# A change to a kernel

A Trainium2 kernel in Tile for eight cores. Each change is traced through the code before it is run; then its result is given, and at the end why.

## The inputs

From the reference program:

~~~python
D_MODEL = 1024
BATCH = 1
SEQ = 512
DEPTH = 1
HEAD_DIM = 64
MOBA_HEADS = 8
NSA_HEADS = 8
NSA_GROUPS = 2
NSA_HPG = NSA_HEADS // NSA_GROUPS
N_HEADS_TOTAL = MOBA_HEADS + NSA_HEADS
MOBA_WIDTH = MOBA_HEADS * HEAD_DIM
NSA_WIDTH = NSA_HEADS * HEAD_DIM
NSA_KV_WIDTH = NSA_GROUPS * HEAD_DIM
MOBA_BLOCK = 256
MOBA_TOPK = 3
CMP_LEN = 32
CMP_STRIDE = 16
CMP_HIDDEN = 256
SEL_BLOCK = 64
SEL_TOPN = 16
WINDOW = 512
NUM_BUCKETS = 32
MAX_DISTANCE = 1024
Q_CHUNK = 64
EPS = 1e-6
NEG = -1e30
BIG = 1e30
SPLIT_SIZES = (MOBA_WIDTH, MOBA_WIDTH, MOBA_WIDTH, MOBA_WIDTH, NSA_WIDTH, NSA_KV_WIDTH, NSA_KV_WIDTH, NSA_KV_WIDTH, NSA_KV_WIDTH, NSA_KV_WIDTH, NSA_KV_WIDTH, 3 * NSA_HEADS, NSA_WIDTH, 2 * D_MODEL)
IN_WIDTH = sum(SPLIT_SIZES)
kernel_name = 'hybrid_moba_nsa_gated_block'
_drawn_inputs = setup_float32
def setup_float32(seed: int = 0) -> dict:
    key = jax.random.key(0)
    ks = jax.random.split(key, 19)
    def normal(k, shape, s):
        return jax.random.normal(k, shape, jnp.float32) * s
    def gain(k, shape):
        return 1.0 + 0.1 * jax.random.normal(k, shape, jnp.float32)
    L = DEPTH
    flat = CMP_LEN * HEAD_DIM
    return {
        'x': normal(ks[0], (BATCH, SEQ, D_MODEL), 1.0),
        'norm_w': gain(ks[1], (L, D_MODEL)),
        'w_in': normal(ks[2], (L, D_MODEL, IN_WIDTH), D_MODEL ** -0.5),
        'q_norm_a': gain(ks[3], (L, HEAD_DIM)),
        'k_norm_a': gain(ks[4], (L, HEAD_DIM)),
        'q_norm_b': gain(ks[5], (L, HEAD_DIM)),
        'k_norm_cmp': gain(ks[6], (L, HEAD_DIM)),
        'k_norm_sel': gain(ks[7], (L, HEAD_DIM)),
        'k_norm_win': gain(ks[8], (L, HEAD_DIM)),
        'cmp_pos_k': normal(ks[9], (L, CMP_LEN, HEAD_DIM), 0.1),
        'cmp_w1_k': normal(ks[10], (L, flat, CMP_HIDDEN), flat ** -0.5),
        'cmp_w2_k': normal(ks[11], (L, CMP_HIDDEN, HEAD_DIM), CMP_HIDDEN ** -0.5),
        'cmp_pos_v': normal(ks[12], (L, CMP_LEN, HEAD_DIM), 0.1),
        'cmp_w1_v': normal(ks[13], (L, flat, CMP_HIDDEN), flat ** -0.5),
        'cmp_w2_v': normal(ks[14], (L, CMP_HIDDEN, HEAD_DIM), CMP_HIDDEN ** -0.5),
        'rel_bias': normal(ks[15], (NUM_BUCKETS, N_HEADS_TOTAL), 0.5),
        'w_branch_a': normal(ks[16], (L, MOBA_WIDTH, D_MODEL), MOBA_WIDTH ** -0.5),
        'w_branch_b': normal(ks[17], (L, NSA_WIDTH, D_MODEL), NSA_WIDTH ** -0.5),
        'w_out': normal(ks[18], (L, D_MODEL, D_MODEL), D_MODEL ** -0.5),
    }
def setup_float32(seed=0):
    import zlib
    import numpy as np
    out = dict(_drawn_inputs(seed))
    spreads = {}
    factors = {'norm_w': 3.103,
     'q_norm_a': 8.0,
     'k_norm_a': 8.0,
     'q_norm_b': 8.0,
     'k_norm_cmp': 8.0,
     'k_norm_sel': 8.0,
     'k_norm_win': 8.0,
     'cmp_pos_k': 8.0,
     'cmp_pos_v': 7.002}
    for name, (base, spread) in spreads.items():
        noise = np.random.default_rng([zlib.crc32(name.encode()), seed]).standard_normal(out[name].shape)
        drawn = base * np.exp(spread * noise) if base else spread * noise
        out[name] = jnp.asarray(drawn.astype(out[name].dtype))
    for name, factor in factors.items():
        out[name] = (out[name] * factor).astype(out[name].dtype)
    return out
def setup_inputs():
    return {k: jnp.asarray(v).astype(jnp.bfloat16) for k, v in setup_float32(0).items()}
~~~

## The kernel

This version passes the check below.

~~~python
import math
import numpy as np
import concourse.bass as bass
from concourse import mybir
from concourse.libnrt import PhysicalAddress, get_dma_mask_from_physical, logical_to_physical_core_id
from concourse.masks import make_identity
BF = mybir.dt.bfloat16
F16 = mybir.dt.float16
F32 = mybir.dt.float32
ALU = mybir.AluOpType
ACTF = mybir.ActivationFunctionType
AX = mybir.AxisListType
GROUPS = [list(range(8))]
EPS = 1e-6
NEG = -1e30
ORDER = """
qk0:T e2:P rsh:P kvs:V rc:P qk1:T sq0:S kvd:V s60:V kv_send:P vz0:T t60:V sq1:S r60:P s61:V t61:V r61:P
parps:T vz1:T qn0:V va1:S sk1:S part:V vd0:V va0:S s81:V th1:S gk:V th0:S vd1:P t81:V qn1:V sk0:S kt0:T
r81:P cw:T th2:S tg0:V zs0:V va3:S qt1:T ke0:V va2:S rb:T qe1:V th3:S loads:V kt1:T cwin:V rbe:S kn1:P
qt0:T zs1:V ch1:T ch0:T ke1:S qe0:V tg1:V s80:V S00:T rv:P S01:T hp0:S nt1:T R00:V hp1:S t80:P R01:V
S02:T hr_send:P E00:S r80:P zt1:T R02:V ne1:S gm1:T c00:V ze1:V E02:S N00:P kn0:V E01:S g0:V c02:V g1:V
N02:P c01:V S20:T S03:T g2:V S23:T gc1:S R20:V nt0:T g3:P R03:V T02:T E20:S N01:P S22:T V02:V gm0:T g4:P
E03:S c20:V R22:V N20:P R23:V gt:S gx1:P E22:S gg:V ne0:V E23:S T01:T c22:V co:T gc0:V T20:T N22:P S10:T
P02:T ck:S V01:S S13:T V20:V c23:V cq:S gx0:P R10:V S21:T P20:T gk1_:S R13:V T00:T T22:T S11:T V00:S
P01:T R21:V V22:S crk:P S12:T vc:P P00:T N23:V gk0_:S zt0:T crp:P R12:V T23:T E21:S g_send:P ckn:P ze0:V
P22:T E12:S V23:V ct:T c21:V c03:V P23:T cke:V E13:S N03:P N21:V cl:T c12:V R11:V T21:T E10:S csc:V N12:P
V21:V T03:T E11:S cmx:V P21:T c10:V c13:V csu:V V03:S N10:P T12:T N13:V c11:V cex:S V12:V T13:T N11:P
crs:V P12:T crc:V V13:S T10:T P03:T crm:V V10:V cnm:V T11:T fa:V cT:T V11:S P13:T cTe:V ya_send:P P11:T
P10:T cP:T fb:V yka:V yb_send:P spin16:T aps1:T aps0:T ykb:V m11:V bps0:T m10:V bps1:T m20:V bps2:T m21:V
bps3:T mT0:V mT1:P m22:V out00:T m23:V mT2:V out01:T mT3:V out02:T out03:T out10:T res0:V out11:T out12:T
out13:T res1:V
"""
def input_shard_spec():
    return {}
def _bucket(dist):
    nf = np.maximum(dist, 16).astype(np.float32)
    large = 16 + (np.log(nf / np.float32(16)) / np.float32(math.log(64)) * np.float32(16)).astype(np.int32)
    return np.where(dist < 16, dist, np.minimum(large, 31))
def _bf16(a):
    import ml_dtypes
    return np.ascontiguousarray(a.astype(ml_dtypes.bfloat16))
def kernel(tc, ins, outs):
    nc = tc.nc
    out = outs[0]
    V, S, P, T = nc.vector, nc.scalar, nc.gpsimd, nc.tensor
    x = ins["x"]
    w_in = ins["w_in"]
    onehot = np.zeros((32, 512), np.float32)
    onehot[_bucket(511 - np.arange(512)), np.arange(512)] = 1.0
    onehot_d = nc.inline_tensor(_bf16(onehot), name="onehot")
    t = np.arange(512)
    cst = np.zeros((128, 128), np.float32)
    cmn = np.where((np.arange(31) * 16 + 31)[None] <= t[:, None], 0.0, NEG).astype(np.float32)
    cst[:, 0:124] = cmn.reshape(4, 128, 31).transpose(1, 0, 2).reshape(128, 124)
    cst[:, 124:128] = (t >= 31).astype(np.float32).reshape(4, 128).T
    cst_d = nc.inline_tensor(cst, name="cst")
    par_np = np.zeros((2, 128, 2), np.float32)
    par_np[0, 0:64] = par_np[1, 64:128] = (0.25, 0.125)
    half_d = nc.inline_tensor(par_np, name="half")
    bias_dram = nc.dram_tensor("bias_scratch", [2, 640], BF)
    with (
        tc.sbuf_pool(name="const", bufs=1) as cp,
        tc.sbuf_pool(name="wts", bufs=1) as wp,
        tc.sbuf_pool(name="act", bufs=1) as ap_,
        tc.sbuf_pool(name="work", bufs=3) as wk,
        tc.sbuf_pool(name="flow", bufs=12) as fl,
        tc.psum_pool(name="mm", bufs=4) as pm,
        tc.psum_pool(name="tp", bufs=2) as pt,
        tc.psum_pool(name="pv", bufs=2) as pv,
        tc.manual_schedule(),
    ):
        xt = ap_.tile([128, 4, 1024], BF, name="xt")
        xr = x[0].rearrange("(k p) c -> p k c", p=128)
        wi = w_in[0].rearrange("(k p) c -> p k c", p=128)
        wkv = wp.tile([128, 8, 128], BF, name="wkv")
        wqk = wp.tile([128, 8, 192], BF, name="wqk")
        wvz = wp.tile([128, 8, 195], BF, name="wvz")
        wgm = wp.tile([128, 8, 256], BF, name="wgm")
        par8 = cp.tile([8, 128], BF, name="par8")
        par = cp.tile([16, 128], BF, name="par")
        nc.sync.dma_start(out=xt[:, 0], in_=xr[:, 0])
        S.dma_start(out=xt[:, 1], in_=xr[:, 1])
        nc.sync.dma_start(out=par8[:], in_=ins["norm_w"][0].rearrange("(k p) -> k p", p=128))
        S.dma_start(out=xt[:, 2], in_=xr[:, 2])
        oh = cp.tile([32, 512], BF, name="oh")
        S.dma_start(out=oh[:], in_=onehot_d[:, :])
        nc.sync.dma_start(out=xt[:, 3], in_=xr[:, 3])
        pid_v = nc.vector.partition_id()
        lv = pid_v % 4
        grp_v = (pid_v // 4) * 4
        fin = ap_.tile([128, 8, 2, 256], BF, name="fin")
        V.memset(fin[:], 0.0)
        mhalf = cp.tile([128, 8], F32, name="mhalf")
        V.memset(mhalf[:], -0.5)
        bsb = cp.tile([2, 640], BF, name="bsb")
        V.memset(bsb[:, 512:640], NEG)
        idb = cp.tile([128, 128], BF, name="idb")
        make_identity(nc, idb[:])
        pid = nc.sync.partition_id()
        nc.sync.dma_start(out=wkv[:], in_=wi[:, :, bass.ds(pid * 128 + 2560, 128)])
        for s, c0 in enumerate((0, 2048, 512)):
            nc.sync.dma_start(out=wqk[:, :, 64 * s : 64 * s + 64], in_=wi[:, :, bass.ds(pid * 64 + c0, 64)])
        pid_p = nc.gpsimd.partition_id()
        relb = cp.tile([32, 2], BF, name="relb")
        rb = ins["rel_bias"].rearrange("b (s h) -> b s h", s=2)
        P.dma_start(out=relb[:], in_=rb[:, :, bass.ds(pid_p, 1)].rearrange("b s h -> b (s h)"))
        kvr = ap_.tile([128, 8, 4, 64], F16, name="kvr")
        hr = ap_.tile([128, 8, 124], F16, name="hr")
        grecv = ap_.tile([128, 8, 2, 64], BF, name="grecv")
        yrecv = ap_.tile([128, 2, 8, 64], BF, name="yrecv")
        all_cm = tc.collective(
            replica_groups=GROUPS, shared_outs=[kvr[:], hr[:], grecv[:], yrecv[:], fin[:]], sems=7
        )
        cc = all_cm.__enter__()
        sem_of = dict(zip(("kv", "hr", "ya", "g", "yb"), cc.sems))
        lj_p = pid_p % 4
        for b, nme in enumerate(("cmp_pos_k", "cmp_pos_v")):
            P.dma_start(out=par[8:16, 64 * b : 64 * b + 64], in_=ins[nme][0, bass.ds(lj_p * 8, 8), :])
        for j, n, nme in (
            (0, 1, "q_norm_a"),
            (1, 3, "q_norm_b"),
            (4, 1, "k_norm_a"),
            (5, 1, "k_norm_sel"),
            (6, 1, "k_norm_win"),
            (7, 1, "k_norm_cmp"),
        ):
            P.dma_start(
                out=par[j : j + n, :].rearrange("o (h d) -> o h d", h=2),
                in_=ins[nme][:, None, :].broadcast_to([n, 2, 64]),
            )
        for s, c0 in enumerate((1024, 1536, 3352)):
            nc.sync.dma_start(out=wvz[:, :, 64 * s : 64 * s + 64], in_=wi[:, :, bass.ds(pid * 64 + c0, 64)])
        nc.sync.dma_start(out=wvz[:, :, 192:195], in_=wi[:, :, bass.ds(pid * 3 + 3328, 3)])
        cstt = cp.tile([128, 128], F32, name="cstt")
        cmask = cstt[:, 0:124].rearrange("p (a b) -> p a b", a=4)
        rowvt = cstt[:, 124:128]
        mk = cp.tile([128, 2], F32, name="mk")
        w1c = wp.tile([128, 8, 256], BF, name="w1c")
        w2c = wp.tile([128, 2, 2, 64], BF, name="w2c")
        ub = cp.tile([128, 2, 512], BF, name="ub")
        wa = wp.tile([128, 4, 1024], BF, name="wa")
        wb = wp.tile([128, 4, 1024], BF, name="wb")
        wout = wp.tile([128, 8, 1024], BF, name="wout")
        xs = wp.tile([128, 512], BF, name="xs")
        hT = ap_.tile([128, 8, 512], F16, name="hT")
        ss = ap_.tile([128, 4], F32, name="ss")
        ms = ap_.tile([128, 4], F32, name="ms")
        rs = ap_.tile([128, 4], F32, name="rs")
        rsh = ap_.tile([128, 4], F32, name="rsh")
        e2 = ap_.tile([128, 4], F32, name="e2")
        nw32 = cp.tile([128, 8], F32, name="nw32")
        idf = cp.tile([128, 128], F16, name="idf")
        def square_dve(i):
            sqj = wk.tile([128, 1024], BF, name="sqj")
            V.tensor_tensor_reduce(sqj[:], xt[:, i], xt[:, i], 1.0, 0.0, ALU.mult, ALU.add, ss[:, i : i + 1])
        def square_act(i):
            sqj = wk.tile([128, 1024], BF, name="sqj")
            S.activation(out=sqj[:], in_=xt[:, i], func=ACTF.Square, accum_out=ss[:, i : i + 1])
        def row_factor(c):
            V.tensor_scalar(ms[:, c], ss[:, c], 1.0 / 1024, EPS, ALU.mult, ALU.add)
            P.tensor_tensor(out=rs[:, c], in0=ms[:, c], in1=mhalf[:, c], op=ALU.pow)
        warm = pv.tile([128, 128], F32, name="pv")
        def warm_up(n):
            for _ in range(n):
                T.matmul(warm[:], lhsT=idb[:], rhs=idb[:], start=True, stop=True)
        warm_up(18)
        square_dve(0)
        square_act(1)
        for i in range(4):
            if i:
                warm_up(4)
            hpa = pm.tile([128, 5, 128], BF, name="mm")
            hpb = pt.tile([128, 3, 128], BF, name="tp")
            for k in range(8):
                T.transpose(hpa[:, k] if k < 5 else hpb[:, k - 5], xt[:, i, 128 * k : 128 * k + 128], idb[:])
            if i == 0:
                nwps = pv.tile([128, 8], BF, name="pv")
                T.transpose(nwps[:], par8[:], idb[0:8, 0:8])
                V.tensor_copy(nw32[:], nwps[:])
            tok = slice(128 * i, 128 * i + 128)
            V.tensor_tensor(
                out=hT[:, 0:5, tok], in0=hpa[:], in1=nw32[:, 0:5, None].broadcast_to([128, 5, 128]), op=ALU.mult
            )
            for k in range(5, 8):
                S.activation(out=hT[:, k, tok], in_=hpb[:, k - 5], func=ACTF.Copy, scale=nw32[:, k : k + 1])
            if i == 1:
                row_factor(slice(0, 2))
        bps = pm.tile([2, 512], F32, name="mm")
        T.matmul(bps[:], lhsT=relb[:], rhs=oh[:], start=True, stop=True)
        square_dve(2)
        square_act(3)
        S.copy(bsb[:, 0:512], bps[:])
        row_factor(slice(2, 4))
        kvps = pv.tile([128, 4, 2, 64], F32, name="pv")
        kvs = ap_.tile([128, 2, 4, 256], F16, name="kvs")
        def send(name, dst, src, shape=None, **pattern):
            recv = sem_of[name]
            inc = cc.remote_dma_broadcast_einops(dst if shape is None else shape, src, remote_sem=recv, **pattern)
            cc.wait_inc(recv, inc, acquire=[dst])
            return cc.last_trigger
        def after(dep, d):
            tc.add_manual_dep(
                d.ins,
                dep.ins.name,
                mybir.DependencyInfo(mybir.DependencyClass.Sync, mybir.DependencyReason.DATA),
                reason="the exchange goes first",
            )
        for i in range(4):
            tok = slice(128 * i, 128 * i + 128)
            for k in range(8):
                T.matmul(kvps[:, i], lhsT=hT[:, k, tok], rhs=wkv[:, k], start=k == 0, stop=k == 7)
        S.copy(idf[:], idb[:])
        for h in range(2):
            nc.sync.dma_start(
                out=ub[:, h],
                in_=bass.AP(bsb.tensor, bsb[h : h + 1, 127:128].offset, [[bsb[:].ap[0][0], 1], [-1, 128], [1, 512]]),
            )
        part = cp.tile([128, 16], F32, name="part")
        posT = part[:, 8:16]
        gk = cp.tile([128, 4], F32, name="gk")
        vall = ap_.tile([128, 4, 2, 64], BF, name="vall")
        zs = ap_.tile([128, 4, 2, 64], F16, name="zs")
        zsT = ap_.tile([128, 2, 512], F16, name="zsT")
        tg = ap_.tile([128, 4, 3], F32, name="tg")
        rv = ap_.tile([128, 4], F32, name="rv")
        qT = ap_.tile([128, 512], F16, name="qT")
        kaT = ap_.tile([64, 512], F16, name="kaT")
        qkn = ap_.tile([128, 4, 3, 64], F16, name="qkn")
        th = ap_.tile([128, 4, 131], F32, name="th")
        sqk = ap_.tile([128, 2, 4, 64], F32, name="sqk")
        s8 = ap_.tile([128, 8], F32, name="s8")
        t8 = ap_.tile([128, 8], F32, name="t8")
        r8 = ap_.tile([128, 8], F32, name="r8")
        kn = ap_.tile([128, 2, 4, 64], F16, name="kn")
        nkT = ap_.tile([128, 2, 512], F16, name="nkT")
        vdup = ap_.tile([128, 2, 4, 2, 64], F16, name="vdup")
        win = ap_.tile([128, 31, 8], F16, name="win")
        hp = ap_.tile([128, 4, 31], F16, name="hp")
        hsum = ap_.tile([128, 2, 124], F32, name="hsum")
        hx = ap_.tile([128, 124], F32, name="hx")
        hu = ap_.tile([128, 124], F32, name="hu")
        hth = ap_.tile([128, 124], F32, name="hth")
        hg = ap_.tile([128, 4, 31], F16, name="hg")
        ckv = ap_.tile([32, 2, 64], F32, name="ckv")
        vcmp = ap_.tile([32, 2, 64], BF, name="vcmp")
        kcs = ap_.tile([32, 64], F32, name="kcs")
        ssk = ap_.tile([32, 1], F32, name="ssk")
        rk = ap_.tile([32, 2], F32, name="rk")
        kcn = ap_.tile([32, 64], F16, name="kcn")
        kcT = ap_.tile([128, 32], F16, name="kcT")
        sc = ap_.tile([128, 4, 31], F32, name="sc")
        mc = ap_.tile([128, 4], F32, name="mc")
        pc = ap_.tile([128, 4, 31], BF, name="pc")
        pcT = ap_.tile([32, 4, 128], BF, name="pcT")
        rsum = ap_.tile([128, 4, 4], F32, name="rsum")
        rinv = ap_.tile([128, 4, 4], F32, name="rinv")
        gsend = ap_.tile([128, 2, 512], BF, name="gsend")
        gcol = ap_.tile([128, 2, 512], F32, name="gcol")
        rcol = ap_.tile([128, 4, 128], BF, name="rcol")
        rrow = ap_.tile([128, 512], F32, name="rrow")
        ysend = ap_.tile([128, 2, 512], BF, name="ysend")
        yk = ap_.tile([128, 2, 4, 64], BF, name="yk")
        live = {}
        count = {}
        step = {}
        def evac(eng, dst, src, scale=None):
            if eng is S:
                if scale is None:
                    S.copy(dst, src)
                else:
                    S.activation(out=dst, in_=src, func=ACTF.Copy, scale=scale)
            elif scale is None:
                eng.tensor_copy(dst, src)
            else:
                eng.tensor_scalar(dst, src, scale, None, ALU.mult)
        def add(name):
            def reg(f):
                step[name] = f
                return f
            return reg
        @add("kvs")
        def _(e):
            V.tensor_tensor(
                out=kvs[:, :, 0].rearrange("p g (t d) -> p g t d", t=4),
                in0=kvps[:].rearrange("p t g d -> p g t d"),
                in1=rs[:, None, :, None].broadcast_to([128, 2, 4, 64]),
                op=ALU.mult,
            )
        @add("kvd")
        def _(e):
            live["kvd"] = e.tensor_copy(kvs[:, :, 1:4], kvs[:, :, 0:1].broadcast_to([128, 2, 3, 256]))
        @add("loads")
        def _(e):
            lj = pid % 4
            for b, nme in enumerate(("cmp_w1_k", "cmp_w1_v")):
                d = nc.sync.dma_start(
                    out=w1c[64 * b : 64 * b + 64],
                    in_=ins[nme][0, bass.ds(lj * 512, 512), :].rearrange("(l d) h -> d l h", d=64),
                )
                if b == 0:
                    after(live["kvd"], d)
            for dst, src in (
                (mk[:], half_d[bass.ds(pid % 2, 1)].rearrange("o p t -> p (o t)")),
                (cstt[:], cst_d[:, :]),
                (w2c[:, 0], ins["cmp_w2_k"][0].rearrange("(a p) d -> p a d", p=128)),
                (w2c[:, 1], ins["cmp_w2_v"][0].rearrange("(a p) d -> p a d", p=128)),
                (wgm[:], wi[:, :, bass.ds(pid * 256 + 3864, 256)]),
                (wa[:, 0:2], ins["w_branch_a"][0].rearrange("(r p) n -> p r n", p=128)[:, 0:2]),
            ):
                nc.sync.dma_start(out=dst, in_=src)
        @add("kv_send")
        def _(e):
            send(
                "kv",
                kvr[:],
                kvs[:].rearrange("p g s f -> p (g s) f"),
                kvr[:].rearrange("p r t d -> p r (t d)"),
                rearrange="R p S f -> S p R f",
            )
        @add("e2")
        def _(e):
            e.tensor_scalar(e2[:], ms[:], EPS, None, ALU.mult)
        @add("rsh")
        def _(e):
            e.tensor_scalar(rsh[:], rs[:], 0.5, None, ALU.mult)
        @add("parps")
        def _(e):
            live["parps"] = pt.tile([128, 16], BF, name="tp")
            T.transpose(live["parps"][:], par[:], idb[0:16, 0:16])
        @add("part")
        def _(e):
            V.tensor_copy(part[:], live["parps"][:])
        @add("gk")
        def _(e):
            V.scalar_tensor_tensor(gk[:], part[:, 0:4], 0.125, part[:, 4:8], ALU.mult, ALU.mult)
        def own(p):
            @add(f"qk{p}")
            def _(e):
                g = pm.tile([128, 2, 256], F32, name="mm")
                for t in range(2):
                    tok = slice(256 * p + 128 * t, 256 * p + 128 * t + 128)
                    for k in range(8):
                        T.matmul(g[:, t, 0:192], lhsT=hT[:, k, tok], rhs=wqk[:, k], start=k == 0, stop=k == 7)
                live["qk", p] = g[:, :, 0:192].rearrange("p t (a d) -> p t a d", d=64)
            @add(f"sq{p}")
            def _(e):
                live["sq", p] = wk.tile([128, 2, 3, 64], F32, name="sq")
                S.activation(out=live["sq", p][:], in_=live["qk", p], func=ACTF.Square)
            @add(f"s6{p}")
            def _(e):
                live["s6", p] = wk.tile([128, 2, 3], F32, name="s6")
                e.tensor_reduce(live["s6", p][:], live["sq", p][:], AX.X, ALU.add)
            @add(f"t6{p}")
            def _(e):
                live["t6", p] = wk.tile([128, 2, 3], F32, name="t6")
                e.scalar_tensor_tensor(
                    live["t6", p][:],
                    live["s6", p][:],
                    1.0 / 64,
                    e2[:, 2 * p : 2 * p + 2, None].broadcast_to([128, 2, 3]),
                    ALU.mult,
                    ALU.add,
                )
            @add(f"r6{p}")
            def _(e):
                live["r6", p] = wk.tile([128, 2, 3], F32, name="r6")
                P.tensor_tensor(
                    out=live["r6", p][:].rearrange("p a b -> p (a b)"),
                    in0=live["t6", p][:].rearrange("p a b -> p (a b)"),
                    in1=mhalf[:, 0:6],
                    op=ALU.pow,
                )
            @add(f"qn{p}")
            def _(e):
                e.tensor_tensor(
                    out=qkn[:, 2 * p : 2 * p + 2],
                    in0=live["qk", p],
                    in1=live["r6", p][:, :, :, None].broadcast_to([128, 2, 3, 64]),
                    op=ALU.mult,
                )
            tok2 = slice(256 * p, 256 * p + 256)
            @add(f"qt{p}")
            def _(e):
                live["qt", p] = pt.tile([128, 2, 128], F16, name="tp")
                for t in range(2):
                    T.transpose(live["qt", p][:, t], qkn[:, 2 * p + t, 0:2], idf[:])
            @add(f"qe{p}")
            def _(e):
                evac(e, qT[:, tok2], live["qt", p][:].rearrange("p a b -> p (a b)"))
            @add(f"kt{p}")
            def _(e):
                live["kt", p] = pt.tile([64, 2, 128], F16, name="tp")
                for t in range(2):
                    T.transpose(live["kt", p][:, t], qkn[:, 2 * p + t, 2], idf[:])
            @add(f"ke{p}")
            def _(e):
                evac(e, kaT[:, tok2], live["kt", p][:].rearrange("p a b -> p (a b)"), gk[0:64, 0:1])
            @add(f"vz{p}")
            def _(e):
                g = pm.tile([128, 2, 256], F32, name="mm")
                live["vz", p] = g
                for t in range(2):
                    tok = slice(256 * p + 128 * t, 256 * p + 128 * t + 128)
                    for k in range(8):
                        T.matmul(g[:, t, 0:195], lhsT=hT[:, k, tok], rhs=wvz[:, k], start=k == 0, stop=k == 7)
            for t in range(2):
                @add(f"th{2 * p + t}")
                def _(e, t=t, i=2 * p + t):
                    S.activation(out=th[:, i], in_=live["vz", p][:, t, 64:195], func=ACTF.Tanh, scale=rsh[:, i : i + 1])
                @add(f"va{2 * p + t}")
                def _(e, t=t, i=2 * p + t):
                    S.activation(
                        out=vall[:, i],
                        in_=live["vz", p][:, t, None, 0:64].broadcast_to([128, 2, 64]),
                        func=ACTF.Copy,
                        scale=rs[:, i : i + 1],
                    )
            @add(f"zs{p}")
            def _(e):
                V.scalar_tensor_tensor(
                    zs[:, 2 * p : 2 * p + 2].rearrange("p t b d -> p t (b d)"),
                    th[:, 2 * p : 2 * p + 2, 0:128],
                    1.0,
                    live["vz", p][:, :, 64:192],
                    ALU.add,
                    ALU.mult,
                )
            @add(f"tg{p}")
            def _(e):
                e.scalar_tensor_tensor(
                    tg[:, 2 * p : 2 * p + 2],
                    th[:, 2 * p : 2 * p + 2, 128:131],
                    1.0,
                    rs[:, 2 * p : 2 * p + 2, None].broadcast_to([128, 2, 3]),
                    ALU.add,
                    ALU.mult,
                )
        own(0)
        own(1)
        def silu_t(b):
            @add(f"zt{b}")
            def _(e):
                live["zt", b] = pt.tile([128, 4, 128], F16, name="tp")
                for i in range(4):
                    for h in range(2):
                        T.transpose(live["zt", b][64 * h : 64 * h + 64, i], zs[:, i, b], idf[:])
            @add(f"ze{b}")
            def _(e):
                evac(e, zsT[:, b], live["zt", b][:].rearrange("p a b -> p (a b)"), mk[:, b : b + 1])
        silu_t(0)
        silu_t(1)
        def received_key(a):
            c = slice(4 * a, 4 * a + 4)
            @add(f"sk{a}")
            def _(e):
                S.activation(out=sqk[:, a], in_=kvr[:, 2 + 2 * a], func=ACTF.Square)
            @add(f"s8{a}")
            def _(e):
                e.tensor_reduce(s8[:, c], sqk[:, a], AX.X, ALU.add)
            @add(f"t8{a}")
            def _(e):
                e.tensor_scalar(t8[:, c], s8[:, c], 1.0 / 64, EPS, ALU.mult, ALU.add)
            @add(f"r8{a}")
            def _(e):
                P.tensor_tensor(out=r8[:, c], in0=t8[:, c], in1=mhalf[:, 0:4], op=ALU.pow)
            @add(f"kn{a}")
            def _(e):
                e.tensor_tensor(
                    out=kn[:, a], in0=kvr[:, 2 + 2 * a], in1=r8[:, c, None].broadcast_to([128, 4, 64]), op=ALU.mult
                )
            @add(f"nt{a}")
            def _(e):
                live["nt", a] = pt.tile([128, 512], F16, name="tp")
                for i in range(4):
                    T.transpose(live["nt", a][64:128, 128 * i : 128 * i + 128], kn[:, a, i], idf[:])
            @add(f"ne{a}")
            def _(e):
                evac(e, nkT[64:128, a], live["nt", a][64:128], gk[64:128, 1 + a : 2 + a])
            @add(f"vd{a}")
            def _(e):
                evac(e, vdup[:, a], kvr[:, 3 + 2 * a][:, :, None, :].broadcast_to([128, 4, 2, 64]))
        received_key(0)
        received_key(1)
        @add("cw")
        def _(e):
            live["cw"] = pm.tile([128, 528], F16, name="mm")
            for i in range(4):
                for b in range(2):
                    T.transpose(live["cw"][64 * b : 64 * b + 64, 128 * i : 128 * i + 128], kvr[:, b, i], idf[:])
        @add("cwin")
        def _(e):
            e.tensor_tensor(
                out=win[:],
                in0=live["cw"][:, bass.ds(lv * 8, 496)].rearrange("p (c l) -> p c l", l=16)[:, :, 0:8],
                in1=posT[:, None, :].broadcast_to([128, 31, 8]),
                op=ALU.add,
            )
        def hidden(b):
            @add(f"ch{b}")
            def _(e):
                live["ch", b] = pm.tile([128, 2, 32], F32, name="mm")
                pb = slice(64 * b, 64 * b + 64)
                for hh in range(2):
                    for l in range(8):
                        T.matmul(
                            live["ch", b][:, hh, 0:31],
                            lhsT=w1c[pb, l, 128 * hh : 128 * hh + 128],
                            rhs=win[pb, :, l],
                            start=l == 0,
                            stop=l == 7,
                        )
            @add(f"hp{b}")
            def _(e):
                evac(e, hp[:, 2 * b : 2 * b + 2], live["ch", b][:, :, 0:31])
        hidden(0)
        hidden(1)
        @add("hr_send")
        def _(e):
            trigger = send("hr", hr[:], hp[:].rearrange("p a c -> p (a c)"), repeat="R p f -> S p R f")
            war = ins["w_branch_a"][0].rearrange("(r p) n -> p r n", p=128)
            after(trigger, nc.sync.dma_start(out=wa[:, 2:4], in_=war[:, 2:4]))
            nc.sync.dma_start(out=wb[:], in_=ins["w_branch_b"][0].rearrange("(r p) n -> p r n", p=128))
            nc.sync.dma_start(out=wout[:], in_=ins["w_out"][0].rearrange("(r p) n -> p r n", p=128))
            for h in range(2):
                nc.sync.dma_start(
                    out=xs[64 * h : 64 * h + 64, :], in_=x[0, bass.ds(pid * 64, 64), 512 * h : 512 * h + 512]
                )
        @add("g0")
        def _(e):
            e.tensor_tensor(
                out=hsum[:], in0=hr[:, bass.ds(grp_v, 2), :], in1=hr[:, bass.ds(grp_v + 2, 2), :], op=ALU.add
            )
        @add("g1")
        def _(e):
            e.tensor_tensor(out=hx[:], in0=hsum[:, 0], in1=hsum[:, 1], op=ALU.add)
        @add("g2")
        def _(e):
            e.tensor_tensor(out=hu[:], in0=hx[:], in1=hx[:], op=ALU.mult)
        @add("g3")
        def _(e):
            e.tensor_scalar(hu[:], hu[:], 0.044715, 1.0, ALU.mult, ALU.add)
        @add("g4")
        def _(e):
            e.tensor_tensor(out=hu[:], in0=hu[:], in1=hx[:], op=ALU.mult)
        @add("gt")
        def _(e):
            S.activation(out=hth[:], in_=hu[:], func=ACTF.Tanh, scale=math.sqrt(2.0 / math.pi))
        @add("gg")
        def _(e):
            e.scalar_tensor_tensor(hg[:].rearrange("p a c -> p (a c)"), hth[:], 1.0, hx[:], ALU.add, ALU.mult)
        @add("co")
        def _(e):
            live["co"] = pm.tile([32, 2, 64], F32, name="mm")
            for b in range(2):
                for hh in range(2):
                    T.matmul(live["co"][0:31, b], lhsT=hg[:, 2 * b + hh], rhs=w2c[:, b, hh], start=hh == 0, stop=hh == 1)
        @add("ck")
        def _(e):
            S.activation(out=ckv[0:31], in_=live["co"][0:31], func=ACTF.Copy, scale=0.5)
        @add("cq")
        def _(e):
            S.activation(out=kcs[0:31], in_=ckv[0:31, 0], func=ACTF.Square, accum_out=ssk[0:31])
        @add("vc")
        def _(e):
            evac(e, vcmp[0:31], ckv[0:31, 1, None, :].broadcast_to([31, 2, 64]))
        @add("crk")
        def _(e):
            e.tensor_scalar(rk[0:31, 0:1], ssk[0:31], 1.0 / 64, EPS, ALU.mult, ALU.add)
        @add("crp")
        def _(e):
            P.tensor_tensor(out=rk[0:31, 1:2], in0=rk[0:31, 0:1], in1=mhalf[0:31, 0:1], op=ALU.pow)
        @add("ckn")
        def _(e):
            e.tensor_scalar(kcn[0:31], ckv[0:31, 0], rk[0:31, 1:2], None, ALU.mult)
        @add("ct")
        def _(e):
            live["ct"] = pt.tile([128, 32], F16, name="tp")
            T.transpose(live["ct"][64:128, 0:31], kcn[0:31], idf[0:31, 0:31])
        @add("cke")
        def _(e):
            evac(e, kcT[64:128, 0:31], live["ct"][64:128, 0:31], gk[64:128, 3:4])
        @add("cl")
        def _(e):
            live["cl"] = pm.tile([128, 4, 32], F32, name="mm")
            for i in range(4):
                T.matmul(
                    live["cl"][:, i, 0:31],
                    lhsT=qT[64:128, 128 * i : 128 * i + 128],
                    rhs=kcT[64:128, 0:31],
                    start=True,
                    stop=True,
                )
        @add("csc")
        def _(e):
            e.tensor_tensor(out=sc[:], in0=live["cl"][:, :, 0:31], in1=cmask, op=ALU.add)
        @add("cmx")
        def _(e):
            e.tensor_reduce(mc[:], sc[:], AX.X, ALU.max)
        @add("csu")
        def _(e):
            e.tensor_tensor(out=sc[:], in0=sc[:], in1=mc[:, :, None].broadcast_to([128, 4, 31]), op=ALU.subtract)
        @add("cex")
        def _(e):
            S.activation(out=pc[:], in_=sc[:], func=ACTF.Exp)
        @add("crs")
        def _(e):
            e.tensor_reduce(rsum[:, :, 3], pc[:], AX.X, ALU.add)
        @add("rv")
        def _(e):
            e.tensor_tensor(out=rv[:], in0=rowvt, in1=tg[:, :, 0], op=ALU.mult)
        @add("crc")
        def _(e):
            e.reciprocal(rinv[:, :, 3], rsum[:, :, 3])
        @add("crm")
        def _(e):
            e.tensor_tensor(out=rinv[:, :, 3], in0=rinv[:, :, 3], in1=rv[:], op=ALU.mult)
        @add("cnm")
        def _(e):
            e.tensor_tensor(out=pc[:], in0=pc[:], in1=rinv[:, :, 3:4].broadcast_to([128, 4, 31]), op=ALU.mult)
        @add("cT")
        def _(e):
            live["cT"] = pt.tile([32, 4, 128], BF, name="tp")
            for i in range(4):
                T.transpose(live["cT"][0:31, i], pc[:, i], idb[:])
        @add("cTe")
        def _(e):
            evac(e, pcT[0:31], live["cT"][0:31])
        def accumulate(b, i, lhsT, rhs):
            key = min(b, 1)
            if ("o", key) not in live:
                live["o", key] = pv.tile([128, 512], F32, name="pv")
            total = 10 if key == 0 else 24
            n = count[key] = count.get(key, 0) + 1
            T.matmul(
                live["o", key][:, 128 * i : 128 * i + 128], lhsT=lhsT, rhs=rhs, start=n == 1, stop=n == total
            )
        @add("cP")
        def _(e):
            for i in range(4):
                accumulate(1, i, vcmp[0:31].rearrange("p h d -> p (h d)"), pcT[0:31, i])
        def attend(b, i):
            n = 128 * (i + 1)
            k = f"{b}{i}"
            @add("S" + k)
            def _(e):
                q, kk = (qT[0:64], kaT[:, 0:n]) if b == 0 else (qT[64:128], nkT[64:128, b - 1, 0:n])
                live["S", b, i] = pm.tile([128, 512], F32, name="mm")
                T.matmul(
                    live["S", b, i][:, 0:n], lhsT=q[:, 128 * i : 128 * i + 128], rhs=kk, start=True, stop=True
                )
            @add("R" + k)
            def _(e):
                live["sb", b, i] = fl.tile([128, 512], F32, name="sb")
                live["nm", b, i] = fl.tile([128, 1], F32, name="nm")
                V.tensor_tensor_reduce(
                    live["sb", b, i][:, 0:n],
                    live["S", b, i][:, 0:n],
                    ub[:, min(b, 1), 384 - 128 * i : 512],
                    -1.0,
                    3e38,
                    ALU.add,
                    ALU.min,
                    live["nm", b, i][:],
                )
            @add("E" + k)
            def _(e):
                live["pr", b, i] = fl.tile([128, 512], BF, name="pr")
                S.activation(
                    out=live["pr", b, i][:, 0:n],
                    in_=live["sb", b, i][:, 0:n],
                    func=ACTF.Exp,
                    bias=live["nm", b, i][:],
                    scale=-1.0,
                    accum_out=rsum[:, i, b : b + 1],
                )
            @add("c" + k)
            def _(e):
                e.reciprocal(rinv[:, i, b : b + 1], rsum[:, i, b : b + 1])
            @add("N" + k)
            def _(e):
                pr = live["pr", b, i]
                factor = rs[:, i : i + 1] if b == 0 else tg[:, i, b : b + 1]
                e.tensor_scalar(pr[:, 0:n], pr[:, 0:n], rinv[:, i, b : b + 1], factor, ALU.mult, ALU.mult)
            @add("T" + k)
            def _(e):
                live["T", b, i] = pt.tile([128, 4, 128], BF, name="tp")
                for j in range(i + 1):
                    T.transpose(live["T", b, i][:, j], live["pr", b, i][:, 128 * j : 128 * j + 128], idb[:])
            @add("V" + k)
            def _(e):
                live["pT", b, i] = fl.tile([128, 4, 128], BF, name="pT")
                evac(e, live["pT", b, i][:, 0 : i + 1], live["T", b, i][:, 0 : i + 1])
            @add("P" + k)
            def _(e):
                vv = vall if b == 0 else vdup[:, b - 1]
                for j in range(i + 1):
                    accumulate(b, i, vv[:, j].rearrange("p h d -> p (h d)"), live["pT", b, i][:, j])
        for b in range(3):
            for i in range(4):
                attend(b, i)
        @add("fa")
        def _(e):
            V.tensor_tensor(out=ysend[:, 0], in0=live["o", 0][:], in1=zsT[:, 0], op=ALU.mult)
        @add("fb")
        def _(e):
            V.tensor_tensor(out=ysend[:, 1], in0=live["o", 1][:], in1=zsT[:, 1], op=ALU.mult)
        def exchange_y(name, b):
            @add(name + "_send")
            def _(e):
                send(name, yrecv[:, b], ysend[:, b], rearrange="R p (S t) -> S p R t")
        exchange_y("ya", 0)
        exchange_y("yb", 1)
        @add("rc")
        def _(e):
            P.tensor_copy(rcol[:], rs[:, :, None].broadcast_to([128, 4, 128]))
        @add("rb")
        def _(e):
            live["rb"] = pm.tile([128, 512], F32, name="mm")
            for i in range(4):
                T.matmul(live["rb"][:, 128 * i : 128 * i + 128], lhsT=rcol[:, i], rhs=idb[:], start=True, stop=True)
        @add("rbe")
        def _(e):
            evac(e, rrow[:], live["rb"][:])
        def gate(a):
            @add(f"gm{a}")
            def _(e):
                live["gm", a] = pm.tile([128, 512], F32, name="mm")
                for k in range(8):
                    T.matmul(
                        live["gm", a][:], lhsT=wgm[:, k, 128 * a : 128 * a + 128], rhs=hT[:, k], start=k == 0, stop=k == 7
                    )
            @add(f"gc{a}")
            def _(e):
                evac(e, gcol[:, a], live["gm", a][:])
            @add(f"gx{a}")
            def _(e):
                e.tensor_tensor(out=gcol[:, a], in0=gcol[:, a], in1=rrow[:], op=ALU.mult)
            @add(f"gk{a}_")
            def _(e):
                S.activation(out=gsend[:, a], in_=gcol[:, a], func=ACTF.Tanh, scale=0.5)
        gate(0)
        gate(1)
        @add("g_send")
        def _(e):
            send("g", grecv[:], gsend[:], rearrange="R p a (S t) -> S p R a t")
        gv = grecv[:].rearrange("p r a t -> p (r a) t")
        xsv = xs[:].rearrange("p (c n) -> p c n", c=2)
        fin_sems = cc.sems[5:7]
        m1 = ap_.tile([128, 8, 64], F32, name="m1")
        m2 = ap_.tile([128, 8, 64], F32, name="m2")
        mT = ap_.tile([128, 8, 64], BF, name="mT")
        res = ap_.tile([128, 2, 256], BF, name="res")
        def spin(n):
            if "warm" not in live:
                live["warm"] = pv.tile([128, 128], F32, name="pv")
            for _ in range(n):
                T.matmul(live["warm"][:], lhsT=idb[:], rhs=idb[:], start=True, stop=True)
        def pairs(b):
            @add("yk" + "ab"[b])
            def _(e):
                V.tensor_tensor(out=yk[:, b], in0=yrecv[:, b, 0:8:2], in1=yrecv[:, b, 1:8:2], op=ALU.add)
        pairs(0)
        pairs(1)
        def branch(name, w, b, ns):
            @add(name)
            def _(e):
                live[name] = pm.tile([128, len(ns), 64], F32, name="mm")
                for n in ns:
                    for r in range(4):
                        T.matmul(
                            live[name][:, n - ns[0]],
                            lhsT=w[:, r, 128 * n : 128 * n + 128],
                            rhs=yk[:, b, r],
                            start=r == 0,
                            stop=r == 3,
                        )
        def merge(q):
            h, qs = q // 2, slice(2 * q, 2 * q + 2)
            if q % 2 == 0:
                branch(f"aps{h}", wa, 0, range(4 * h, 4 * h + 4))
                @add(f"m1{h}")
                def _(e):
                    hs = slice(4 * h, 4 * h + 4)
                    V.scalar_tensor_tensor(m1[:, hs], gv[:, hs], 1.0, live[f"aps{h}"][:], ALU.add, ALU.mult)
            branch(f"bps{q}", wb, 1, range(2 * q, 2 * q + 2))
            @add(f"m2{q}")
            def _(e):
                V.scalar_tensor_tensor(
                    m2[:, qs], gv[:, 8 + 2 * q : 10 + 2 * q], 1.0, live[f"bps{q}"][:], ALU.add, ALU.mult
                )
            @add(f"mT{q}")
            def _(e):
                e.tensor_tensor(out=mT[:, qs], in0=m1[:, qs], in1=m2[:, qs], op=ALU.add)
        for q in range(4):
            merge(q)
        def out_columns(c):
            def part(q):
                @add(f"out{c}{q}")
                def _(e):
                    if q == 0:
                        live["out", c] = pt.tile([128, 256], F32, name="tp")
                    for r in range(2 * q, 2 * q + 2):
                        for h in range(2):
                            T.matmul(
                                live["out", c][64 * h : 64 * h + 64],
                                lhsT=mT[:, r],
                                rhs=wout[:, r, 512 * h + 256 * c : 512 * h + 256 * c + 256],
                                start=r == 0,
                                stop=r == 7,
                            )
            for q in range(4):
                part(q)
            @add(f"res{c}")
            def _(e):
                V.tensor_tensor(out=res[:, c], in0=live["out", c][:], in1=xsv[:, c], op=ALU.add)
        out_columns(0)
        out_columns(1)
        print("STEP","START","-",nc.get_next_instruction_name())
        engine = {"V": V, "S": S, "P": P, "T": T}
        for item in ORDER.split():
            name, _, e = item.partition(":")
            if name.startswith("spin"):
                spin(int(name[4:]))
            else:
                step[name](engine[e]); print("STEP", name, e, nc.get_next_instruction_name())
        for arm in tc.SwitchCoreId([mybir.EngineType.Pool]):
            node = arm.node_id_4
            base = arm.logical - arm.logical % 8
            phys = [logical_to_physical_core_id(base + r, node) for r in range(8)]
            mine = arm.logical % 8
            to = PhysicalAddress.from_phys(phys[0], node_id=node)
            for c in range(2):
                cc.remote_dma(
                    fin[:, mine, c],
                    res[:, c],
                    remote_sem=fin_sems[c],
                    pid=to.pnc,
                    routing_id=to.rid,
                    dma_engine_mask=get_dma_mask_from_physical(phys[mine], phys[0]),
                )
            if mine == 0:
                total = sum(get_dma_mask_from_physical(p, phys[0]).bit_count() for p in phys)
                for c in range(2):
                    cc.wait_inc(fin_sems[c], total, acquire=[fin[:, :, c]])
        all_cm.__exit__(None, None, None)
        outv = out[0].rearrange("(r t) (h c n) -> h c t r n", t=64, h=2, c=2)
        for c in range(2):
            for h, q in enumerate((nc.sync, S)):
                q.dma_start(out=outv[h, c], in_=fin[64 * h : 64 * h + 64, :, c])
~~~

## The check

Each version is built for the chip and then run in the instruction-level simulator with its race detector on. The run must end, and the outputs must be finite and agree with the reference within bounds. A version can fail by a data race, a semaphore race, a deadlock, NaN or inf, wrong values, a read of memory that it has not written, or a refusal by the build. The simulator fills memory that was never written with NaN and refuses most reads of bytes that still belong to an earlier tile. Tile gives a tile its slot at its first write; tiles of one tag take their slots in the order in which the code first writes them, while other ready work may be reordered; a deadlock over slots is found when the kernel is built.

## Change 1, to the kernel above

~~~diff
--- before.py
+++ after.py
@@ -14,21 +14,21 @@
 EPS = 1e-6
 NEG = -1e30
 ORDER = """
-qk0:T e2:P rsh:P kvs:V rc:P qk1:T sq0:S kvd:V s60:V kv_send:P vz0:T t60:V sq1:S r60:P s61:V t61:V r61:P
-parps:T vz1:T qn0:V va1:S sk1:S part:V vd0:V va0:S s81:V th1:S gk:V th0:S vd1:P t81:V qn1:V sk0:S kt0:T
-r81:P cw:T th2:S tg0:V zs0:V va3:S qt1:T ke0:V va2:S rb:T qe1:V th3:S loads:V kt1:T cwin:V rbe:S kn1:P
-qt0:T zs1:V ch1:T ch0:T ke1:S qe0:V tg1:V s80:V S00:T rv:P S01:T hp0:S nt1:T R00:V hp1:S t80:P R01:V
-S02:T hr_send:P E00:S r80:P zt1:T R02:V ne1:S gm1:T c00:V ze1:V E02:S N00:P kn0:V E01:S g0:V c02:V g1:V
-N02:P c01:V S20:T S03:T g2:V S23:T gc1:S R20:V nt0:T g3:P R03:V T02:T E20:S N01:P S22:T V02:V gm0:T g4:P
-E03:S c20:V R22:V N20:P R23:V gt:S gx1:P E22:S gg:V ne0:V E23:S T01:T c22:V co:T gc0:V T20:T N22:P S10:T
-P02:T ck:S V01:S S13:T V20:V c23:V cq:S gx0:P R10:V S21:T P20:T gk1_:S R13:V T00:T T22:T S11:T V00:S
-P01:T R21:V V22:S crk:P S12:T vc:P P00:T N23:V gk0_:S zt0:T crp:P R12:V T23:T E21:S g_send:P ckn:P ze0:V
-P22:T E12:S V23:V ct:T c21:V c03:V P23:T cke:V E13:S N03:P N21:V cl:T c12:V R11:V T21:T E10:S csc:V N12:P
-V21:V T03:T E11:S cmx:V P21:T c10:V c13:V csu:V V03:S N10:P T12:T N13:V c11:V cex:S V12:V T13:T N11:P
-crs:V P12:T crc:V V13:S T10:T P03:T crm:V V10:V cnm:V T11:T fa:V cT:T V11:S P13:T cTe:V ya_send:P P11:T
-P10:T cP:T fb:V yka:V yb_send:P spin16:T aps1:T aps0:T ykb:V m11:V bps0:T m10:V bps1:T m20:V bps2:T m21:V
-bps3:T mT0:V mT1:P m22:V out00:T m23:V mT2:V out01:T mT3:V out02:T out03:T out10:T res0:V out11:T out12:T
-out13:T res1:V
+rc:P e2:V kvs:V kvd:V qk0:T rsh:P qk1:T sq0:S kv_send:P loads:V vz0:T parps:T s60:V t60:V r60:P sq1:S
+s61:V t61:V part:V va0:S sk0:S sk1:S vz1:T r61:P th1:S qn0:V gk:V qt0:T kt0:T s80:V va1:S cw:T s81:V
+th0:S t80:P th2:S qn1:V qe0:V zs0:V ke0:S cwin:V qt1:T t81:V S00:T kt1:T qe1:V r80:P th3:S va2:S R00:V
+va3:S ch1:T ke1:S tg0:V ch0:T zs1:V S01:T kn0:P hp1:S hp0:S R01:V E00:S E01:S nt0:T S03:T ne0:V zt1:T
+ze1:S S02:T r81:P hr_send:P R03:V S12:T c01:V tg1:V R02:V kn1:P vd1:P S13:T c00:V N01:P nt1:T g0:V g1:V
+vd0:P E03:S R12:V rv:V gm0:T S11:T T01:T E02:S c02:V ne1:S S21:T R13:V zt0:T E12:S S10:T c03:V R11:V g2:P
+V01:S g3:P g4:P S22:T gt:S c12:V N02:P T02:T gc0:S R21:V E11:S gg:V co:T ck:S N12:P R10:V E10:S S20:T
+ze0:V cq:S R22:V R20:V S23:T R23:V c10:V T12:T E22:S V02:V N03:P N00:P crk:P c22:V E20:S crp:P N22:P
+V12:V E23:S ckn:V gm1:T N10:V ct:T c11:V c20:V cke:V T03:T P12:T c23:V cl:T N20:P T00:T V03:V csc:V E13:S
+rb:T V00:S E21:S T10:T cmx:V V10:V csu:V P02:T T22:T c13:V V22:V P01:T cex:S N11:P N23:P c21:V T11:T
+N13:P P03:T V11:V T20:T crs:V P10:T P00:T V20:V T23:T gc1:S crc:V fa:V crm:P P20:T T13:T cnm:V rbe:S
+N21:P V23:S P11:T P22:T V13:S vc:S cT:T P23:T gx0:V T21:T P13:T cTe:V ya_send:P gx1:P cP:T gk0_:S V21:V
+P21:T fb:V gk1_:S g_send:P yb_send:P yka:V spin16:T aps0:T aps1:T ykb:V m10:V bps0:T bps1:T m11:V m20:V
+bps2:T m21:V bps3:T mT0:V m22:V m23:V mT1:P mT2:V out00:T out01:T mT3:V out02:T out03:T out10:T out11:T
+res0:V out12:T out13:T res1:V
 """
 def input_shard_spec():
     return {}
@@ -266,13 +266,11 @@
         def evac(eng, dst, src, scale=None):
             if eng is S:
                 if scale is None:
-                    S.copy(dst, src)
-                else:
-                    S.activation(out=dst, in_=src, func=ACTF.Copy, scale=scale)
-            elif scale is None:
-                eng.tensor_copy(dst, src)
-            else:
-                eng.tensor_scalar(dst, src, scale, None, ALU.mult)
+                    return S.copy(dst, src)
+                return S.activation(out=dst, in_=src, func=ACTF.Copy, scale=scale)
+            if scale is None:
+                return eng.tensor_copy(dst, src)
+            return eng.tensor_scalar(dst, src, scale, None, ALU.mult)
         def add(name):
             def reg(f):
                 step[name] = f
@@ -511,14 +509,16 @@
                         )
             @add(f"hp{b}")
             def _(e):
-                evac(e, hp[:, 2 * b : 2 * b + 2], live["ch", b][:, :, 0:31])
+                live["hp", b] = evac(e, hp[:, 2 * b : 2 * b + 2], live["ch", b][:, :, 0:31])
         hidden(0)
         hidden(1)
         @add("hr_send")
         def _(e):
-            trigger = send("hr", hr[:], hp[:].rearrange("p a c -> p (a c)"), repeat="R p f -> S p R f")
+            send("hr", hr[:], hp[:].rearrange("p a c -> p (a c)"), repeat="R p f -> S p R f")
             war = ins["w_branch_a"][0].rearrange("(r p) n -> p r n", p=128)
-            after(trigger, nc.sync.dma_start(out=wa[:, 2:4], in_=war[:, 2:4]))
+            d = nc.sync.dma_start(out=wa[:, 2:4], in_=war[:, 2:4])
+            for b in range(2):
+                after(live["hp", b], d)
             nc.sync.dma_start(out=wb[:], in_=ins["w_branch_b"][0].rearrange("(r p) n -> p r n", p=128))
             nc.sync.dma_start(out=wout[:], in_=ins["w_out"][0].rearrange("(r p) n -> p r n", p=128))
             for h in range(2):
~~~

### Trace

1. Hunks in order.
 - `ORDER`: new issue order and some new engines (`ckn:V`, `N10:V`, `vc:S`, `kn0:P`, `vd0:P`, `g2:P`, `crm:P`, `gx1:P`, `ke0:S`, `ze1:S`, `ne1:S`, `gc0:S`, `rbe:S`, `V00:S`). Touches PSUM tags `mm` (4), `tp` (2), `pv` (2) and the order of sends.
 - `evac`: returns the instruction.
 - `hp{b}`: stores it in `live["hp", b]`.
 - `hr_send`: the `wa[:, 2:4]` load now waits on both `hp` evacuations, not on the trigger.

2. Is any step missing or doubled? S, R, E, c, N, T, V, P each appear for 00–03, 10–13, 20–23. The compression chain (`cw cwin ch hp hr_send g0..g4 gt gg co ck cq crk crp ckn ct cke cl csc cmx csu cex crs crc crm cnm cT cTe cP vc`) is whole. `own`, `received_key`, `silu_t`, `gate` and the tail also appear once each.

3. Does a read precede its writer? First trips: `kvd:V` precedes `loads:V`, which uses `live["kvd"]`. `s60 t60 r60` come before `qn0`, and `e2:V` precedes `t60`. `part` precedes `gk`, which precedes `ke0:S`. `th1`, `th0` precede `zs0` and `tg0`. `qe0`, `ke0` precede `S00`; `qe1`, `ke1` precede `S03`. Middle: `ne0` precedes `S12`, `ne1` precedes `S21`, `tg1` precedes `rv` and every `N1x`. `c22` precedes `N22`, `c10` precedes `N10`, `c20` precedes `N20`. Last: `c21 N21 T21 V21 P21` stand in that order. `vc:S` and `cTe:V` both precede `cP`. `rbe` precedes `gx0` and `gx1`, which precede `gk0_`, `gk1_`, which precede `g_send`. No name is read before it is stored.

4. `mm` slots, four banks. Before the list, `bps` has been copied out.
 - At `vz1`: `qk0` (until `qn0`), `qk1`, `vz0`, `vz1`: four.
 - At `cw`: `qk1`, `vz0`, `vz1`, `cw`: four, `qn0` having passed.
 - At `ch0`: `vz1` (until `zs1`), `ch1`, `ch0`: three.
 - At `S21`: `S13`, `gm0`, `S11`, `S21`: four.
 - At `S10`: `R13` has passed, leaving `gm0`, `S11`, `S21`, `S10`: four.
 - At `S22`: `R11` has passed, leaving `gm0`, `S21`, `S10`, `S22`: four.
 - At `co`: `S10`, `S22`, `co`. Later `gm1`, `cl`, `rb` overlap by at most two.
 - Tail: `aps1`, `bps0`, `bps1` is the widest, three.

5. If slots went strictly round, `ch0` would want the slot of `vz1`, freed by the next item `zs1:V`, and `S22` would want that of `gm0`, freed later by `gc0:S`. Could that close a cycle? `zs1` needs `th2`, `th3`, `vz1`, all issued before `ch0`. Ahead of `gc0` on S stands `gt`, fed by `g2:P`, `g3:P`, `g4:P` from the received `hr`; none needs `S22` or later TensorE work. Each wait would end either way. With free slots neither wait arises, since step 4 never exceeds four.

6. `tp`, two banks. `qt0`,`kt0` live until `qe0`,`ke0`; `qt1` follows both. `kt1` sits beside `qt1`. `nt1` (to `ne1`) sits beside `T01` (to `V01`); `zt0` follows `ne1`; `T02` follows `V01`; `T12` follows `ze0:V`; `ct` follows `V02` and `V12`. `T03`,`T00`; `T10` after both evacuations. `T23` (to `V23:S`) beside `T13` (to `V13:S`); then `cT`, `T21`. `out10` beside the first output tile. Never three.

7. `pv`: `o1` is first written at `P12`, `o0` at `P02`; `warm`, `nwps`, `kvps` are finished. The new warm tile at `spin16` can need at most `fb`, which follows `P21`, already issued on TensorE. No cycle.

8. Accumulation. `P12` is n=1 for key 1 with start set, clearing the bank; the remaining matmuls overwrite clear columns, then add. The count is 3 (`P12`), 1, 1, 2, 3, 4, 4 (`P13`), 4 (`cP`), 2 (`P21`): 24, so stop falls in `P21`, before `fb`. Key 0: `P02` 3, `P01` 2, `P03` 4, `P00` 1 = 10, before `fa`. The Trainium skill's PSUM page gives this flag rule: one clearing matmul per bank, later groups in disjoint columns.

9. Engines. Does a GpSimd item touch PSUM? `kn0`, `vd0` read `kvr`; `g2`, `g4` read `hx`, `hu`; `crm` reads `rinv`, `rv`; `gx1` reads `gcol`, `rrow`; `N..` read `pr`; `mT1` reads `m1`, `m2`. All are SBUF, as the PSUM page's ban on GpSimd requires. ScalarE takes `ke0`, `ne1`, `ze1` with [P,1] fp32 scales at the same start partition as the output (0, 64, 0). `vc:S` copies a broadcast SBUF row to `vcmp[0:31]`. `ckn:V` and `N10:V` have [P,1] fp32 scalars.

10. PSUM sharing: `zs1:V` reads `vz1`, and its data needs only `th2`, `th3`. On ScalarE the order is now `th3`, `va2`, `va3`, so `va2` and `va3` read the same bank with no data edge to `zs1`. Could VectorE and ScalarE collide? The PSUM page says two engines reading one bank and quadrant collide, reads included. The kernel gives no semaphores itself: `live["vz", p]` is a framework tile, and the framework's bank-level tracking serialises any same-bank pair of two engines within a tensor. That orders `va3` before `zs1`.

11. The new dependency. `hp1:S`, `hp0:S` call `evac(S, ...)`, hence `return S.copy(dst, src)`; both names exist before `hr_send`. `after` uses `dep.ins.name`, the attribute used on `live["kvd"]`, a `tensor_copy` result. That `S.copy` returns such a handle is not printed, but ScalarE builders emit instructions the same way. `d` on the sync queue waits on two earlier ScalarE instructions, which need `w1c` loaded by `loads`, ahead of `d` on that queue, so no cycle.

12. What did the dropped trigger edge protect? `wa[:, 2:4]` is read first by `aps0`, and its DMA shares no bytes with `hp` or `hr`. Only DMA timing changes.

13. Exchanges: order is now kv, hr, ya, g, yb, each with its own semaphore through `sem_of[name]`, the same on all cores. `sk0:S` stalls ScalarE for kv; `kv_send` needs only `kvs`, `kvd` on VectorE. `g0:V` stalls for hr, issued earlier on GpSimd from `hp`. `ya_send` waits on `fa`, whose inputs precede it. Even a blocking receive on GpSimd would be met, since every core sends first.

14. In-place and shared tiles: the last `c` write to `rinv` is `c21:V`, ahead of `crc:V` and `crm:P`; `cnm:V` follows `crm`. `flow` tags each take 12 tiles for 12 slots, so nothing there is reused.

15. Weighing: nothing found fails. The riskiest new access is `zs1:V` against `va2:S`/`va3:S` on the bank of `vz1`, closed by allocation through `g = pm.tile(...)` in `vz{p}`, which puts both under bank tracking. Remaining doubt lies in that tracking, slot choice at `S22` and the unprinted `S.copy` return. The forecast is a pass.

Verdict before the run: it passes the check (chance of passing: 88 in 100).

### Result

The version passed the check.

## Why change 1 passed

A near version read memory that it had not written, or went out of bounds:

~~~text
concourse.bass_interp.WorkerFailure: Worker process crashed during simulation: 1 (exit code 1), 2 (exit code 1), 3 (exit code 1), 4 (exit code 1), 6 (exit code 1), 7 (exit code 1), 8 (exit code 1)
Worker 1 raised RuntimeError: Attempt to read data for sbuf tensor w1c_178 (id: 25) accessed memory that's uninitialized
(The other workers' errors are in this exception's `raised`, and on stderr.)
~~~

From that version to this one:

~~~diff
--- before.py
+++ after.py
@@ -15,17 +15,17 @@
 NEG = -1e30
 ORDER = """
-rc:P e2:V kvs:V kvd:V qk0:T rsh:P qk1:T sq0:S kv_send:P vz0:T parps:T s60:V t60:V r60:P sq1:S s61:V t61:V
-part:V va0:S sk0:S sk1:S vz1:T r61:P th1:S qn0:V gk:V qt0:T kt0:T s80:V va1:S cw:T s81:V th0:S t80:P
-th2:S qn1:V qe0:V zs0:V ke0:S cwin:V qt1:T t81:V S00:T kt1:T qe1:V r80:P th3:S va2:S R00:V va3:S ch1:T
-ke1:S tg0:V ch0:T zs1:V S01:T kn0:P hp1:S hp0:S R01:V E00:S E01:S nt0:T S03:T ne0:V zt1:T ze1:S S02:T
-r81:P hr_send:P R03:V S12:T c01:V tg1:V R02:V kn1:P vd1:P S13:T c00:V N01:P nt1:T g0:V g1:V vd0:P E03:S
-R12:V rv:V gm0:T S11:T T01:T E02:S c02:V ne1:S S21:T R13:V zt0:T E12:S S10:T c03:V R11:V g2:P V01:S g3:P
-g4:P S22:T gt:S c12:V N02:P T02:T gc0:S R21:V E11:S gg:V co:T ck:S N12:P R10:V E10:S S20:T ze0:V cq:S
-R22:V R20:V S23:T R23:V c10:V T12:T E22:S V02:V N03:P N00:P crk:P c22:V E20:S crp:P N22:P V12:V E23:S
-ckn:V gm1:T N10:V ct:T c11:V c20:V cke:V T03:T P12:T c23:V cl:T N20:P T00:T V03:V csc:V E13:S rb:T V00:S
-E21:S T10:T cmx:V V10:V csu:V P02:T T22:T c13:V V22:V P01:T cex:S N11:P N23:P c21:V T11:T N13:P P03:T
-V11:V T20:T crs:V P10:T P00:T V20:V T23:T gc1:S crc:V fa:V crm:P P20:T T13:T cnm:V rbe:S N21:P V23:S
-P11:T P22:T V13:S vc:S cT:T P23:T gx0:V T21:T P13:T cTe:V ya_send:P gx1:P cP:T gk0_:S V21:V P21:T fb:V
-gk1_:S g_send:P yb_send:P yka:V spin16:T aps0:T loads:V aps1:T ykb:V m10:V bps0:T bps1:T m11:V m20:V
+rc:P e2:V kvs:V kvd:V qk0:T rsh:P qk1:T sq0:S kv_send:P loads:V vz0:T parps:T s60:V t60:V r60:P sq1:S
+s61:V t61:V part:V va0:S sk0:S sk1:S vz1:T r61:P th1:S qn0:V gk:V qt0:T kt0:T s80:V va1:S cw:T s81:V
+th0:S t80:P th2:S qn1:V qe0:V zs0:V ke0:S cwin:V qt1:T t81:V S00:T kt1:T qe1:V r80:P th3:S va2:S R00:V
+va3:S ch1:T ke1:S tg0:V ch0:T zs1:V S01:T kn0:P hp1:S hp0:S R01:V E00:S E01:S nt0:T S03:T ne0:V zt1:T
+ze1:S S02:T r81:P hr_send:P R03:V S12:T c01:V tg1:V R02:V kn1:P vd1:P S13:T c00:V N01:P nt1:T g0:V g1:V
+vd0:P E03:S R12:V rv:V gm0:T S11:T T01:T E02:S c02:V ne1:S S21:T R13:V zt0:T E12:S S10:T c03:V R11:V g2:P
+V01:S g3:P g4:P S22:T gt:S c12:V N02:P T02:T gc0:S R21:V E11:S gg:V co:T ck:S N12:P R10:V E10:S S20:T
+ze0:V cq:S R22:V R20:V S23:T R23:V c10:V T12:T E22:S V02:V N03:P N00:P crk:P c22:V E20:S crp:P N22:P
+V12:V E23:S ckn:V gm1:T N10:V ct:T c11:V c20:V cke:V T03:T P12:T c23:V cl:T N20:P T00:T V03:V csc:V E13:S
+rb:T V00:S E21:S T10:T cmx:V V10:V csu:V P02:T T22:T c13:V V22:V P01:T cex:S N11:P N23:P c21:V T11:T
+N13:P P03:T V11:V T20:T crs:V P10:T P00:T V20:V T23:T gc1:S crc:V fa:V crm:P P20:T T13:T cnm:V rbe:S
+N21:P V23:S P11:T P22:T V13:S vc:S cT:T P23:T gx0:V T21:T P13:T cTe:V ya_send:P gx1:P cP:T gk0_:S V21:V
+P21:T fb:V gk1_:S g_send:P yb_send:P yka:V spin16:T aps0:T aps1:T ykb:V m10:V bps0:T bps1:T m11:V m20:V
 bps2:T m21:V bps3:T mT0:V m22:V m23:V mT1:P mT2:V out00:T out01:T mT3:V out02:T out03:T out10:T out11:T
 res0:V out12:T out13:T res1:V
~~~

The place that the near version breaks is the position of `loads:V`. That step alone writes `w1c`, `mk`, `cstt`, `w2c`, `wgm` and `wa[:, 0:2]`, and the change moves it. In this version it stands directly after `kv_send:P`. Every reader comes later in `ORDER`; among them, `ch1:T` and `ch0:T` take `lhsT=w1c[pb, l, ...]`, `ze1:S` takes `mk`, `rv:V` takes `rowvt` from `cstt`, `gm0:T` takes `wgm`, `co:T` takes `w2c`, and `aps0:T` takes `wa`. The framework can therefore see each load as the earlier write and make its readers wait for it.

The near version differs in this alone: `loads:V` follows `aps0:T`. `ch1:T`, the first reader of any of these six in the list, was then traced with no earlier write of `w1c`. The message names that buffer: "w1c_178 ... accessed memory that's uninitialized".

The rule comes from the check and the message: a version can fail by a read of memory that it has not written, as with this matmul's `lhsT`. In the code, a dependency on a write issued later cannot protect an earlier read. `loads:V` also stays after `kvd:V`, so `live["kvd"]` exists for `after(live["kvd"], d)`. Nothing here was run on a chip.

The trace in hindsight. The forecast was right. Step 3 should have decided it, but it checks `live` names and on-chip results and places `loads` only against `kvd`. It never places `loads` before `ch1`, `ze1`, `rv`, `gm0`, `co` or `aps0`. Step 11 touches `w1c` only for queue order, so the real risk was closed in part.

Step 1 is false for four items under "new engines": `gx1:P`, `ne1:S`, `rbe:S` and `V00:S` had the same engines before the change. The recounts of steps 4, 6 and 8 hold: at most four `mm` banks, two `tp` banks, and 24 and 10 matmuls.

Step 11 rested on an unprinted return of `S.copy`; the build settles that it serves `after`. The run reported no race on the `vz1` bank of step 10.

To carry over. When a reordering moves a step that loads several constants, list every buffer the step writes and place each buffer's first reader after it in the issue order; checking stored tile names alone leaves such loads out.
